# Multi-layer token mixers and feed-forward with streamed split-precision weight products

A Trainium2 kernel in raw Bass, and a series of changes to it. Each change is traced through the code, then its result is given.

The program is traced into four queues (`pe`, `av`, `dv`, `po`) of instructions and semaphore waits, and a further queue streams weights from DRAM. `Stream` loads weight units into three raw buffers, splits each piece into a high and a low part held in five slots, and accumulates three matmuls per 128-row slice into a PSUM bank. `pre_norm` scales the hidden state into `hH` and `hL` and sums its squares; `finish_norm` turns the sums into the reciprocal root `rB`, by which each projection of the hidden state is multiplied as it leaves PSUM. The mixers run projections and the attention or recurrence parts as interleaved Python generators. An instruction queued by `do` or `dma` returns a pair of semaphore and count, and its consumers pass that pair as a wait; `Bank.free` does this for PSUM banks.

## The inputs

The reference program's inputs, by name, type and shape:

~~~text
x: float32 [1, 512, 1024]
w_in: float32 [1, 1024, 3084]
w_out: float32 [1, 1024, 1024]
norm_mix_pre: float32 [1, 1024]
norm_mix_post: float32 [1, 1024]
norm_ffn_pre: float32 [1, 1024]
norm_ffn_post: float32 [1, 1024]
rwkv_mu: float32 [1, 1024]
rwkv_w0: float32 [1, 256]
rwkv_w_up: float32 [1, 64, 256]
rwkv_a0: float32 [1, 256]
rwkv_a_up: float32 [1, 64, 256]
rwkv_g_up: float32 [1, 128, 256]
rwkv_k_k: float32 [1, 256]
rwkv_k_a: float32 [1, 256]
rwkv_r_k: float32 [1, 4, 64]
rwkv_ln_w: float32 [1, 256]
rwkv_ln_b: float32 [1, 256]
mlstm_conv_w: float32 [1, 4, 256]
mlstm_conv_b: float32 [1, 256]
mlstm_b_i: float32 [1, 4]
mlstm_b_f: float32 [1, 4]
mlstm_norm: float32 [1, 256]
swa_sinks: float32 [1, 4]
fox_b_f: float32 [1, 4]
rel_bias: float32 [32, 4]
ffn_w_up: float32 [1, 1024, 5632]
ffn_conv_w: float32 [1, 3, 2816]
ffn_conv_b: float32 [1, 2816]
ffn_w_down: float32 [1, 2816, 1024]
ffn1_norm_2: float32 [1, 1024]
ffn1_w_gate_2: float32 [1, 1024, 2816]
ffn1_w_up_2: float32 [1, 1024, 2816]
ffn1_w_down_2: float32 [1, 2816, 1024]
mix_norm_2: float32 [1, 1024]
w_in_2: float32 [1, 1024, 3088]
w_a2_2: float32 [1, 16, 256]
b_a_2: float32 [1, 256]
gla_out_norm_2: float32 [1, 128]
conv_w_2: float32 [1, 3, 512]
w_out_2: float32 [1, 1024, 1024]
ffn2_norm_2: float32 [1, 1024]
ffn2_w_gate_2: float32 [1, 1024, 2816]
ffn2_w_up_2: float32 [1, 1024, 2816]
ffn2_w_down_2: float32 [1, 2816, 1024]
final_norm_2: float32 [1024]
~~~

## The kernel

This version passes the check below. Parts that the changes do not touch are left out, as marked.

~~~python
import math
from contextlib import ExitStack
import numpy as np
import concourse.bass as bass
from concourse import mybir
F = mybir.dt.float32
R = mybir.dt.float32r
ALU = mybir.AluOpType
ACT = mybir.ActivationFunctionType
AX = mybir.AxisListType
MUL, ADD, SUB, MAX, MIN = ALU.mult, ALU.add, ALU.subtract, ALU.max, ALU.min
T = 512
NEG = -1.0e30
class Queue:
    def __init__(self, nc, ctx, name):
        self.name = name
        self.sem = ctx.enter_context(nc.semaphore("s_" + name))
        self.items, self.n, self.passed = [], 0, {}
    def wait(self, *points):
        for d in points:
            if isinstance(d, list):
                self.wait(*d)
            elif d is not None and self.passed.get(id(d[0]), 0) < d[1]:
                self.passed[id(d[0])] = d[1]
                self.items.append((None, d[0], d[1]))
    def do(self, fn, *points):
        self.n += 1
        self.put(fn, self.sem, 1, *points)
        return (self.sem, self.n)
    def put(self, fn, sem, by, *points):
        self.wait(*points)
        self.items.append((fn, sem, by))
    def quiet(self, fn, *points):
        self.put(fn, None, 0, *points)
    def dma(self, fn, counter, *points):
        counter.n += 16
        self.put(fn, counter.sem, 16, *points)
        return (counter.sem, counter.n)
    def run(self, eng):
        for fn, sem, by in self.items:
            if fn is None:
                eng.wait_ge(sem, by)
            elif sem is None:
                fn(eng)
            else:
                fn(eng).then_inc(sem, by)
class Counter:
    def __init__(self, nc, ctx, name):
        self.sem, self.n = ctx.enter_context(nc.semaphore("d_" + name)), 0
class Bank:
    def __init__(self, nc, ctx, name):
        self.t = ctx.enter_context(nc.psum_tensor(name, [128, 512], F))
        self.free = None
class Banks:
    def __init__(self, banks):
        self.banks, self.i = banks, 0
    def next(self):
        b = self.banks[self.i % len(self.banks)]
        self.i += 1
        return b
class Prog:
    def __init__(self, nc, ctx):
        self.nc, self.ctx = nc, ctx
        self.pe = Queue(nc, ctx, "pe")
        self.av = Queue(nc, ctx, "act")
        self.dv = Queue(nc, ctx, "dve")
        self.po = Queue(nc, ctx, "pool")
        self.count = 0
    def sb(self, ctx, shape, dt=F):
        self.count += 1
        return ctx.enter_context(self.nc.sbuf_tensor(f"t{self.count}", list(shape), dt))
    def counter(self):
        self.count += 1
        return Counter(self.nc, self.ctx, f"c{self.count}")
    def act(self, out, in_, func, *deps, bias=0.0, scale=1.0, accum=None):
        return self.av.do(lambda e: e.activation(out, in_, func, bias=bias, scale=scale,
                                                 **({} if accum is None else {"accum_out": accum})), *deps)
    def copy(self, out, in_, *deps, q=None):
        if q is None or q is self.av:
            return self.av.do(lambda e: e.activation(out, in_, ACT.Copy), *deps)
        return q.do(lambda e: e.tensor_copy(out, in_), *deps)
    def tt(self, out, a, b, op, *deps, q=None):
        return (q or self.dv).do(lambda e: e.tensor_tensor(out, a, b, op), *deps)
    def ts(self, out, a, s1, s2, op0, op1, *deps, q=None):
        if s2 is None:
            return (q or self.dv).do(lambda e: e.tensor_scalar(out, a, s1, None, op0), *deps)
        return (q or self.dv).do(lambda e: e.tensor_scalar(out, a, s1, s2, op0, op1), *deps)
    def stt(self, out, a, s, b, op0, op1, *deps):
        return self.dv.do(lambda e: e.scalar_tensor_tensor(out=out, in0=a, scalar=s, in1=b, op0=op0, op1=op1), *deps)
    def reduce(self, out, in_, op, *deps):
        return self.dv.do(lambda e: e.tensor_reduce(out, in_, AX.X, op), *deps)
    def recip(self, out, in_, *deps):
        return self.dv.do(lambda e: e.reciprocal(out, in_), *deps)
    def scan(self, out, d0, d1, init, op0, op1, *deps):
        return self.dv.do(lambda e: e.tensor_tensor_scan(out, d0, d1, init, op0, op1), *deps)
    def mset(self, out, v, *deps, q=None):
        return (q or self.po).do(lambda e: e.memset(out, v), *deps)
    def mm(self, out, w, x, start, stop, *deps, last=False):
        fn = lambda e: e.matmul(out, w, x, start=start, stop=stop, skip_group_check=True)
        return self.pe.do(fn, *deps) if last else self.pe.quiet(fn, *deps)
    def tr(self, out, in_, ident, *deps, last=False):
        fn = lambda e: e.transpose(out, in_, ident)
        return self.pe.do(fn, *deps) if last else self.pe.quiet(fn, *deps)
RAW, CUT = 3, 5
class Stream:
    def __init__(self, p, ctx, units):
        sem = lambda n: ctx.enter_context(p.nc.semaphore(n))
        self.p, self.units = p, units
        self.raw = [p.sb(ctx, [128, 1024]) for _ in range(RAW)]
        self.hi = [p.sb(ctx, [128, 512], R) for _ in range(CUT)]
        self.lo = [p.sb(ctx, [128, 512], R) for _ in range(CUT)]
        self.s_load = [sem(f"s_load{n}") for n in range(RAW)]
        self.s_head, self.s_tail, self.s_used = sem("s_head"), sem("s_tail"), sem("s_used")
        self.pieces = [(u, h, min(h + 4, nk) - h) for u, (_, nk) in enumerate(units) for h in range(0, nk, 4)]
        self.cut = self.at = 0
    def loads(self, sp, others):
        cut = np.cumsum([(nk + 3) // 4 for _, nk in self.units])
        for u, (src, nk) in enumerate(self.units):
            if u == 1:
                others(sp)
            if u >= RAW:
                sp.wait_ge(self.s_tail, int(cut[u - RAW]))
            sp.dma_start(self.raw[u % RAW][:, 0:nk * 128], src).then_inc(self.s_load[u % RAW], 16)
        for n in range(min(RAW, len(self.units))):
            sp.wait_ge(self.s_load[n], 16 * len(range(n, len(self.units), RAW)))
    def split(self, i):
        u, h, nk = self.pieces[i]
        raw = self.raw[u % RAW][:, h * 128:(h + nk) * 128]
        hi, lo = self.hi[i % CUT][:, 0:nk * 128], self.lo[i % CUT][:, 0:nk * 128]
        self.p.av.put(lambda e: e.activation(hi, raw, ACT.Copy), self.s_head, 1,
                         (self.s_load[u % RAW], 16 * (u // RAW + 1)), (self.s_used, i - CUT + 1))
        self.p.dv.put(lambda e: e.tensor_tensor(lo, raw, hi.bitcast(F), SUB), self.s_tail, 1,
                         (self.s_head, i + 1))
    def product(self, *args):
        g = self.parts(*args)
        while True:
            try:
                next(g)
            except StopIteration as end:
                return end.value
    def parts(self, out, units, xh, xl, *free):
        pe = self.p.pe
        total = sum(self.units[self.pieces[self.at][0] + j][1] for j in range(units))
        k = 0
        while k < total:
            for i in range(self.cut, min(self.at + CUT - 1, len(self.pieces))):
                self.split(i)
                self.cut = i + 1
            i = self.at
            pe.wait((self.s_tail, i + 1), *free)
            nk = self.pieces[i][2]
            for j in range(nk):
                hi = self.hi[i % CUT][:, j * 128:j * 128 + 128]
                lo = self.lo[i % CUT][:, j * 128:j * 128 + 128]
                self.p.mm(out, hi, xh[k], k == 0, False, xl[k][1])
                self.p.mm(out, hi, xl[k][0], False, False)
                if j < nk - 1:
                    self.p.mm(out, lo, xh[k], False, False)
                else:
                    x, stop = xh[k], k == total - 1
                    pe.put(lambda e, lo=lo, x=x, stop=stop: e.matmul(out, lo, x, start=False, stop=stop,
                                                                        skip_group_check=True), self.s_used, 1)
                k += 1
            self.at += 1
            if k < total:
                yield
        return (self.s_used, self.at)
def together(*gens):
    gens = list(gens)
    while gens:
        for g in list(gens):
            try:
                next(g)
            except StopIteration:
                gens.remove(g)
        yield
def drive(gens):
    gens = list(gens)
    while gens:
        for g in list(gens):
            try:
                next(g)
            except StopIteration:
                gens.remove(g)
VEC = ["norm_mix_pre", "norm_mix_post", "norm_ffn_pre", "norm_ffn_post", "rwkv_mu", "rwkv_w0", "rwkv_a0",
# ... lines 186 to 188 left out
WID = {"norm_mix_pre": 8, "norm_mix_post": 8, "norm_ffn_pre": 8, "norm_ffn_post": 8, "rwkv_mu": 8,
# ... lines 190 to 197 left out
NVEC = _at
CST = {"ident": 128, "ones": 128, "bones": 128,
# ... lines 200 to 206 left out
NCST = _at
CA = CPOS["m64"]
CB = CPOS["flip"]
# ... lines 210 to 213 left out
    def put(name, a, off=0):
        c[0:a.shape[0], CPOS[name] + off:CPOS[name] + off + a.shape[1]] = a
# ... lines 216 to 240 left out
def mixer1(p, A, bank, W, pk, cA, col, hH, hL, rB, state, rstd_of, tap):
    ident, ones, bones = (cA[:, CPOS[n]:CPOS[n] + 128] for n in ("ident", "ones", "bones"))
    HALF = [slice(0, 64), slice(64, 128)]
    def four(ap, w=128):
        return ap.rearrange("p (q t) -> p q t", q=4)
    def over(mask, n=4):
        return mask.unsqueeze(1).broadcast_to([128, n, 128])
    def run(xh, xl, fence, scratch, sq, acc):
        ctx = ExitStack()
        tile = lambda w=T: p.sb(ctx, [128, w])
        for q in (p.av, p.dv, p.po):
            q.wait(fence)
        cb = tile(CPOS["onehot"] - CB)
        ups = tile(512)
        ld = p.counter()
        p.av.dma(lambda e: e.dma_start(cb[:, :], A["cst"][:, CB:CPOS["onehot"]]), ld)
        p.av.dma(lambda e: e.dma_start(ups[0:64, 0:256], A["rwkv_w_up"]), ld)
        p.av.dma(lambda e: e.dma_start(ups[64:128, 0:256], A["rwkv_a_up"]), ld)
        cbt = p.av.dma(lambda e: e.dma_start(ups[:, 256:512], A["rwkv_g_up"]), ld)
        for q in (p.pe, p.av, p.dv, p.po):
            q.wait(cbt)
        C = {n: cb[:, CPOS[n] - CB:CPOS[n] - CB + CST[n]] for n in ("flip", "upS", "upI", "loM", "upM0", "neg",
                                                                      "reset128")}
        zp = [tile(T + 3) for _ in range(2)]
        zpf = [p.mset(t[:, 0:3], 0.0) for t in zp]
        par = tile(16)
        mu = pk[:, POS["rwkv_mu"]:POS["rwkv_mu"] + 8]
        p.ts(par[:, 0:8], mu, -1.0, 1.0, MUL, ADD)
        p.ts(par[:, 8:10], pk[:, POS["rwkv_w0"]:POS["rwkv_w0"] + 2], 0.5, None, MUL, None)
        p.ts(par[:, 10:12], pk[:, POS["rwkv_a0"]:POS["rwkv_a0"] + 2], 0.5, None, MUL, None)
        part = p.ts(par[:, 12:14], pk[:, POS["rwkv_k_a"]:POS["rwkv_k_a"] + 2], -1.0, 1.0, MUL, ADD)
        p.av.wait(part)
        p.dv.wait(part)
        pb = Banks([bank[0], bank[1]])
        end, tok, used = {}, {}, {}
        wa, gd = tile(), tile()
        rkv = [[tile() for _ in range(3)] for _ in range(2)]
# ... lines 278 to 282 left out
        VX = tile(4 * 4 * 65)
        PP = tile(1280)
        O = [tile(256) for _ in range(2)]
        TR, UT, hb = tile(), tile(144), tile(1024)
        sm = tile(64)
        Y = {}
        ysf = [tile() for _ in range(4)]
        hl = [None] * 8
        slot = [0]
        def proj():
            def product():
                b = pb.next()
                m = yield from W.parts(b.t[:, :], 1, xh, xl, b.free)
                end["pe"] = m
                return b, m
            def plain(dst, *deps):
                b, m = yield from product()
                b.free = end["rB"] = t = p.tt(dst, b.t[:, :], rB[:, :], MUL, m, state["rB"], *deps)
                return t
            def halves(tiles, *deps):
                b, m = yield from product()
                for a in range(2):
                    t = p.stt(tiles[a][HALF[a], :], b.t[HALF[a], :], 0.125, rB[HALF[a], :], MUL, MUL, m,
                              state["rB"], *deps)
                b.free = end["rB"] = t
                return t
            def padded():
                b, m = yield from product()
                s = slot[0] = 1 - slot[0]
                b.free = end["rB"] = t = p.tt(zp[s][:, 3:], b.t[:, :], rB[:, :], MUL, m, state["rB"], zpf[s])
                return s, t
            def shifted(dst, i):
                s, t = yield from padded()
                a = p.act(dst[:, :], zp[s][:, 3:], ACT.Copy, t, scale=par[:, i:i + 1])
                zpf[s] = t = p.stt(dst[:, :], zp[s][:, 2:T + 2], col("rwkv_mu", i), dst[:, :], MUL, ADD, a)
                return t
# ... lines 319 to 350 left out
            for n in range(2):
# ... lines 352 to 359 left out
                if n == 0:
                    for h in range(4):
                        z = p.mset(mqz[h][:, :], 0.0, used["swa"], q=p.po)
                        tok["mq"] = p.act(mqz[h][32 * h:32 * h + 32, :], dst[32 * h:32 * h + 32, :], ACT.Silu, a, z)
                else:
# ... lines 365 to 369 left out
            for j in range(2):
                t = yield from plain(mo[j][:, :], used["swa"], tok["mq"])
                a = p.act(mo[j][:, :], mo[j][:, :], ACT.Tanh, t, scale=0.5)
                tok["mo", j] = p.ts(mo[j][:, :], mo[j][:, :], 0.5, 0.5, MUL, ADD, a)
                yield
            state["h"] = [end["pe"]] * 8
            state["rB_read"] = end["rB"]
            used["proj"] = end["pe"]
        ab = Banks([bank[4], bank[5], bank[6]])
        tb = bank[7]
        P, PT = [sq[0], sq[1]], [acc, PP]
        pfree, tfree = list(state["sq"]), [state.get("acc_read"), None]
        ofree, count = [None, None], [0]
        def block(i, h, terms, width, vs, vt, v, dst, sink, *deps):
            b = ab.next()
            n = count[0] % 2
            count[0] += 1
            m = None
            for t, (w, x, lo, hi) in enumerate(terms):
                m = p.mm(b.t[:, lo:hi], w, x, t == 0, t == len(terms) - 1, b.free, *deps, last=t == len(terms) - 1)
            s0, s1, s2, s3 = (sm[:, 8 * n + c:8 * n + c + 1] for c in range(4))
            a = p.reduce(s0, b.t[:, 0:width], MAX, m)
            if sink is None:
                a = p.ts(s1, s0, -1.0, None, MUL, None, a)
            else:
                a = p.ts(s1, s0, sink, -1.0, MAX, MUL, a)
            e = p.act(P[n][:, 0:width], b.t[:, 0:width], ACT.Exp, a, pfree[n], bias=s1, accum=s2)
            if sink is not None:
                e2 = p.act(s3, sink, ACT.Exp, a, bias=s1)
                a = p.tt(s2, s2, s3, ADD, e, e2)
            else:
                a = e
            r = p.recip(s2, s2, a)
            yield
            nb = width // 128
            for c in range(nb):
                m = p.tr(tb.t[:, 128 * c:128 * c + 128], P[n][:, 128 * c:128 * c + 128], ident, e, tb.free,
                         last=c == nb - 1)
            pfree[n] = m
            tb.free = c = p.copy(PT[n][:, 0:width], tb.t[:, 0:width], m, tfree[n],
                                 q=p.av if n else p.dv)
            yield
            for k in range(nb):
                m = p.mm(b.t[:, 0:64], PT[n][:, 128 * k:128 * k + 128], v(vs[k]), k == 0, k == nb - 1, c, vt, r,
                         last=k == nb - 1)
            tfree[n] = m
            b.free = p.ts(dst[:, 64 * h:64 * h + 64], b.t[:, 0:64], s2, None, MUL, None, m, r, ofree[i % 2])
            yield
        def turn(i, Yp, *deps):
            for c in range(2):
                m = p.tr(tb.t[:, 128 * c:128 * c + 128], O[i % 2][:, 128 * c:128 * c + 128], ident, tb.free,
                         *deps, last=c == 1)
            ofree[i % 2] = m
            for c in range(2):
                t = p.copy(Yp[c][:, 128 * i:128 * i + 128], tb.t[:, 128 * c:128 * c + 128], m)
            tb.free = t
            return t
        def tokens(src, dst, ready, *deps):
            for n in range(4):
                m = p.tr(tb.t[:, 128 * n:128 * n + 128], src[:, 128 * n:128 * n + 128], ident, ready, tb.free,
                         last=n == 3)
            t = dst(m)
            tb.free = t
            return t
        def attention():
            oh = PP
            l2 = p.counter()
            p.av.dma(lambda e: e.dma_start(oh[0:32, 0:384], A["cst"][0:32, CPOS["onehot"]:CPOS["onehot"] + 384]), l2)
            p.av.dma(lambda e: e.dma_start(oh[0:4, 384:768], A["cst"][0:4, CPOS["negrow"]:CPOS["negrow"] + 384]), l2)
            t = p.av.dma(lambda e: e.dma_start(oh[0:32, 768:772], A["rel_bias"]), l2)
            b = ab.next()
            m = p.mm(b.t[0:4, 0:384], oh[0:32, 768:772], oh[0:32, 0:384], True, True, t, b.free, last=True)
            b.free = t = p.tt(oh[0:4, 384:768], oh[0:4, 384:768], b.t[0:4, 0:384], ADD, m)
            t = p.av.dma(lambda e: e.dma_start(scratch.ap(), oh[0:4, 384:768]), l2, t)
            tfree[1] = t
            while "gates" not in tok:
                yield
            X, G2 = hb[:, 0:T], hb[:, T:2 * T]
# ... lines 448 to 452 left out
            a = p.ts(G2, G2, 1.0, None, ADD, None, a)
            a = p.act(G2, G2, ACT.Ln, a)
            yield
            l = TR
# ... lines 457 to 469 left out
            H = hb
# ... lines 471 to 475 left out
            SV = VX[:, 0:T]
            vt = tokens(sv, lambda m: p.copy(SV, tb.t[:, :], m), tok["sv"])
            def swa_block(i, h):
                s0, width = (0, 128) if i == 0 else (128 * (i - 1), 256)
                kv = h // 2
                q = sqz[h % 2][kv][:, 128 * i:128 * i + 128]
                terms = [(q, sk[:, s0:s0 + width], 0, width),
                         (C["flip"], H[:, 256 * h + 256 - width:256 * h + 256], 0, width)]
                return block(i, h, terms, width, range(s0 // 128, i + 1), vt,
                             lambda n: SV[:, 128 * n + 64 * kv:128 * n + 64 * kv + 64],
                             O[i % 2], col("sinks", h), tok["sq", h % 2], tok["sk"], tH)
# ... lines 487 to 494 left out
            FV = VX[:, 0:1024].rearrange("p (n c) -> p n c", n=4)
# ... lines 496 to 498 left out
            def fox_block(i, h):
                j, a = h // 2, h % 2
                width = 128 * (i + 1)
                terms = [(fqz[j][a][:, 128 * i:128 * i + 128], fk[j][:, 0:width], 0, width),
                         (ident[:, 64 + h:65 + h].broadcast_to([128, 128]), TR[:, 0:width], 0, width),
                         (ident, C["neg"], width - 128, width)]
                return block(i, h, terms, width, range(i + 1), vt, lambda n: FV[:, n, 64 * h:64 * h + 64],
                             O[i % 2], None, tok["fq", j], tok["fk", j], tok["TR"])
# ... lines 507 to 514 left out
            VV = VX[:, :].rearrange("p (n h c) -> p n h c", n=4, h=4)
# ... lines 516 to 521 left out
            OM = hb[:, :].rearrange("p (n c) -> p n c", n=4)
            at = [0, 512, 896, 1152]
            GB, EE = sq[0], [sq[1], acc]
            ef, pf, gf = [foxed, foxed], [foxed] * 4, foxed
            nf = None
            for h in range(4):
# ... lines 528 to 532 left out
                for k in range(4):
                    w = T - 128 * k
                    E = EE[k % 2]
# ... lines 536 to 568 left out
            a = p.ts(sm[:, 32:48], sm[:, 32:48], 1.0 / 64, 1e-6, MUL, ADD, ms)
            a = p.act(sm[:, 32:48], sm[:, 32:48], ACT.Ln, a)
            a = p.act(sm[:, 32:48], sm[:, 32:48], ACT.Exp, a, scale=-0.5)
            for h in range(4):
                dst = OM[:, :, 64 * h:64 * h + 64]
                t = p.tt(dst, dst, sm[:, 32 + 4 * h:36 + 4 * h].unsqueeze(2).broadcast_to([128, 4, 64]), MUL, a)
            yield
            while ("mo", 1) not in tok or "proj" not in used:
                yield
            for j in range(2):
# ... lines 579 to 581 left out
                tb.free = s = p.stt(mo[j][:, :], tb.t[:, :], col("mlstm_norm", j), mo[j][:, :], MUL, MUL, m,
                                    tok["mo", j])
                hl[2 + j] = split_tile(p, hH, hL, 2 + j, mo[j][:, :], s, used["proj"])
                Y[2 + j] = s
            for k in range(4):
                hl[4 + k] = split_tile(p, hH, hL, 4 + k, ysf[k][:, :], Y[4 + k], used["proj"])
            state["sq"] = [gf, ef[0]]
            state["acc_read"] = [pf[0], ef[1], ef[0]]
        rb = Banks([bank[2], bank[3]])
        tmp = [tile() for _ in range(7)]
        Bn = tile()
        KK, RZ = [tile() for _ in range(2)], [tile() for _ in range(2)]
        Vt, Kt, Bt = tile(), tile(), tile()
        NT, QB, QK = tile(), tile(), tile()
        RS, SA, SS = tile(128), tile(128), tile(128)
        al = tile(4)
        def rwkv():
            zz = [p.mset(t[a][HALF[1 - a], :], 0.0, q=p.dv) for t in (KK, RZ) for a in range(2)][-1]
            while ("rkv", 0, 2) not in tok:
                yield
            w = p.act(wa[0:64, :], wa[0:64, :], ACT.Tanh, tok["wa"])
            g = p.act(gd[:, :], gd[:, :], ACT.Tanh, tok["gd"], scale=0.5)
            g = p.ts(gd[:, :], gd[:, :], 0.5, 0.5, MUL, ADD, g)
            old = None
            em = math.exp(-0.5)
            for j in range(2):
                while ("rkv", j, 2) not in tok:
                    yield
                rt, kt, vt = (tok["rkv", j, n] for n in range(3))
                r, k, v = rkv[j]
                a_, Cs, Cc, E, t1, ldt, kk = tmp
                cols = slice(128 * j, 128 * j + 128)
                b = rb.next()
# ... lines 615 to 676 left out
                for g2 in range(2):
                    def masked(lhs, rhs, dst, mask):
                        b = rb.next()
                        for c in range(4):
                            n = slice(256 * g2 + 128 * (c // 2), 256 * g2 + 128 * (c // 2) + 128)
                            m = p.mm(b.t[:, 128 * c:128 * c + 128], lhs(c % 2)[:, n], rhs(c % 2)[:, n], True, True,
                                     b.free, *toks, last=c == 3)
                        b.free = t = p.tt(four(dst[:, :]), four(b.t[:, :]), over(mask), MUL, m, seq, prepped)
                        return t
# ... lines 686 to 727 left out
                    for nn in range(2):
# ... lines 729 to 769 left out
                        yield
                y, c1, c2 = r, tmp[6], tmp[0]
                b = rb.next()
                m = p.mm(b.t[:, :], bones, y[:, :], True, True, ty, b.free, last=True)
                b.free = t = p.stt(y[:, :], b.t[:, :], -1.0 / 64, y[:, :], MUL, ADD, m)
                s = p.act(c1[:, :], y[:, :], ACT.Square, t)
                yield
                b = rb.next()
                m = p.mm(b.t[:, :], bones, c1[:, :], True, True, s, b.free, last=True)
                b.free, x = rstd_of(b.t[:, :], 1.0 / 64, p.eps[:, 1:2], c1[:, :], m, s)
                x = p.tt(y[:, :], y[:, :], c1[:, :], MUL, x)
                x = p.ts(y[:, :], y[:, :], col("rwkv_ln_w", j), col("rwkv_ln_b", j), MUL, ADD, x)
                x = p.tt(y[:, :], y[:, :], v[:, :], ADD, x, tv2, q=p.po)
                yield
                b = rb.next()
                m = p.mm(b.t[:, :], ups[:, 256 + 128 * j:384 + 128 * j], gd[:, :], True, True, g, b.free, last=True)
                b.free = Y[j] = p.tt(y[:, :], b.t[:, :], y[:, :], MUL, m, x)
                old = [(q.sem, q.n) for q in (p.pe, p.dv, p.av, p.po)]
                while "proj" not in used:
                    yield
                hl[j] = split_tile(p, hH, hL, j, y[:, :], Y[j], used["proj"])
# ... lines 791 to 795 left out
def split_tile(p, hH, hL, k, src, *deps):
    a = p.copy(hH[k][:, :], src, *deps)
    return p.tt(hL[k][:, :], src, hH[k][:, :].bitcast(F), SUB, a)
def mixer2(p, A, bank, W, pk, cA, col, hH, hL, rB, state, rstd_of, tap):
    ident, ones = (cA[:, CPOS[n]:CPOS[n] + 128] for n in ("ident", "ones"))
    def run(xh, xl):
# ... lines 802 to 805 left out
        wa = tile(256)
        ld = p.counter()
        p.av.dma(lambda e: e.dma_start(m64[:, :], A["cst"][:, CPOS["m64"]:CPOS["m64"] + 64]), ld, state.get("x_pe"))
        p.av.dma(lambda e: e.dma_start(reset[:, :], A["cst"][:, CPOS["reset64"]:CPOS["reset64"] + T]), ld)
        small = p.av.dma(lambda e: e.dma_start(wa[0:16, :], A["w_a2_2"]), ld)
        z = [tile() for _ in range(13)]
        zt = [None] * 13
        Y = z[9:13] + [tile() for _ in range(4)]
        Yt = [None] * 8
        cu = [tile(T + 2) for _ in range(2)]
        cg, cb = [tile() for _ in range(2)], [tile() for _ in range(2)]
        zero = [p.mset(c[:, 0:2], 0.0, state.get("x_pe")) for c in cu]
        pb = Banks([bank[0], bank[1]])
        end = {}
        def proj():
            def one(dst, *deps):
                b = pb.next()
                m = yield from W.parts(b.t[:, :], 1, xh, xl, b.free)
                b.free = t = p.tt(dst, b.t[:, :], rB[:, :], MUL, m, state["rB"], *deps)
                end["pe"], end["rB"] = m, t
                return t
            for i in range(13):
                zt[i] = yield from one(z[i][:, :])
                yield
            last = [None, None]
            for i in range(4):
                s = i % 2
                tu = yield from one(cu[s][:, 2:], zero[s], last[s])
                yield
                tc = yield from one(cg[s][:, :])
                t = p.tt(cu[s][:, 2:], cu[s][:, 2:], cg[s][:, :], MUL, tu, tc, q=p.po)
                yield
                tb = yield from one(cb[s][:, :], last[s])
                a = p.act(Y[4 + i][:, :], cu[s][:, 2:], ACT.Copy, t, last[s], scale=col("conv_w_2", 8 + i))
                a = p.stt(Y[4 + i][:, :], cu[s][:, 1:T + 1], col("conv_w_2", 4 + i), Y[4 + i][:, :], MUL, ADD, a)
                a = p.stt(Y[4 + i][:, :], cu[s][:, 0:T], col("conv_w_2", i), Y[4 + i][:, :], MUL, ADD, a)
                last[s] = Yt[4 + i] = p.tt(Y[4 + i][:, :], Y[4 + i][:, :], cb[s][:, :], MUL, a, tb, q=p.po)
                yield
            state["h"] = [end["pe"]] * 8
            state["rB_read"] = end["rB"]
            for i in range(4):
# ... lines 847 to 850 left out
        B = [tile() for _ in range(2)]
        D = [tile() for _ in range(2)]
        E = [tile() for _ in range(2)]
        QX, QH = ([[tile() for _ in range(2)] for _ in range(2)] for _ in range(2))
        KH = k
        KX = [tile(2048) for _ in range(2)]
        PT = [tile(1024) for _ in range(2)]
        KT = [[tile() for _ in range(2)] for _ in range(2)]
        VT = [tile(), v[0], v[1], v[2]]
        S = KX
        dec = tile(16)
        def gla():
# ... lines 863 to 895 left out
                def decay(n, a0, a1, clamp):
                    d = p.tt(D4 if n == 0 else D[j][:, 0:8 * n].rearrange("p (c t) -> p c t", c=8), a0, a1, SUB,
                             Bt[j], dfree[j])
                    w = T if n == 0 else 8 * n
                    if clamp:
                        d = p.ts(D[j][:, 0:w], D[j][:, 0:w], 1280.0, None, MIN, None, d, q=p.po)
                    e = p.act(E[j][:, 0:w], D[j][:, 0:w], ACT.Exp, d, efree[j], scale=1.0 / 16)
                    dfree[j] = e
                    return e
# ... lines 905 to 983 left out
            for h in range(4):
                j, hh = h // 2, h % 2
                b = gb.next()
                for c in range(8):
                    o = b.t[:, 64 * c:64 * c + 64]
                    if c:
                        p.mm(o, S[j][:, 128 * c:128 * c + 128], QH[j][hh][:, 64 * c:64 * c + 64], True, False,
                             st[j][c], qh[j], b.free)
                    at = hh * 512 + 64 * c
                    m = p.mm(o, VT[h][:, 128 * (c // 2):128 * (c // 2) + 128], PT[j][:, at:at + 64], c == 0, True,
                             ptt[j], vtt[h], b.free, last=c == 7)
                qs = E[h % 2]
                a = p.act(qs[:, :], b.t[:, :], ACT.Square, m, efree[h % 2])
                b2 = gb.next() if h != 3 else bank[7]
                m2 = p.mm(b2.t[:, :], ones, qs[:, :], True, True, a, b2.free, last=True)
                efree[h % 2] = m2
                rs = D[h % 2]
                b2.free, t = rstd_of(b2.t[:, :], 1.0 / 128, p.eps[:, 0:1], rs[:, :], m2, dfree[h % 2])
                b.free = t = p.stt(B[h % 2][:, :], b.t[:, :], col("gla_out_norm_2"), rs[:, :], MUL, MUL, t,
                                   ob[h - 2] if h >= 2 else None)
                dfree[h % 2] = t
                ob.append(t)
                while zt[9 + h] is None:
                    yield
                sg = p.act(g[h][:, :], g[h][:, :], ACT.Silu, zt[9 + h])
                Yt[h] = p.tt(g[h][:, :], B[h % 2][:, :], g[h][:, :], MUL, t, sg, q=p.po)
                ob[h] = Yt[h]
                yield
        drive([proj(), gla()])
        for h in range(4):
            hl[h] = split_tile(p, hH, hL, h, Y[h][:, :], end["pe"], Yt[h])
        p.tap_y("y2", Y, Yt)
        ctx.close()
        return hl
    return run
def build(nc, A, out, stages=(1, 2, 3, 4, 5, 6), taps=None):
    with ExitStack() as ctx:
        p = Prog(nc, ctx)
        bank = [Bank(nc, ctx, f"bank{i}") for i in range(8)]
        def units_of(w, ks):
            n, _, k, _ = w.shape
            res = []
            for c in range(n):
                for k0 in range(0, k, ks):
                    k1 = min(k0 + ks, k)
                    res.append((w[c, :, k0:k1, :].rearrange("p k c -> p (k c)"), k1 - k0))
            return res
        def pairs(a, b):
            return [x for ab in zip(a, b) for x in ab]
# ... lines 1033 to 1050 left out
        scratch = nc.dram_tensor("bias_rows", (4, 384), F)
# ... lines 1052 to 1054 left out
        W = Stream(p, ctx, units)
# ... lines 1056 to 1059 left out
        def load_x(sp):
            for k in range(8):
                sp.dma_start(first[k][:, :], A["xt"][k * 128:(k + 1) * 128, :]).then_inc(ldx[k].sem, 16)
        xtok = [(c.sem, 16) for c in ldx]
        def col(name, i=0, r=slice(0, 128)):
            return pk[r, POS[name] + i:POS[name] + i + 1]
        for q in (p.dv, p.av, p.po, p.pe):
            q.wait(have)
        p.mset(eps[:, 0:1], 1e-6)
        p.av.wait(p.mset(eps[:, 1:2], 64e-5))
        state = {"rB": None, "h": [None] * 8, "acc": None, "sq": [None, None], "rbank": None}
        rR = []
        def square_in(k, src, *deps):
            q, sum_, last = (p.dv, acc2, "acc2") if k % 2 else (p.po, acc, "acc")
            if k < 2:
                a = state[last] = p.act(sum_[:, :], src, ACT.Square, state.get("acc_read"), *deps)
                return a
            s = sq[k % 2]
            a = p.act(s[:, :], src, ACT.Square, state["sq"][k % 2], *deps)
            state[last] = state["sq"][k % 2] = p.tt(sum_[:, :], sum_[:, :], s[:, :], ADD, a, state[last], q=q)
            return a
        def rstd_of(psum, mean, eps_, dst, ready, old):
            a = p.act(dst, psum, ACT.Ln, ready, old, scale=mean, bias=eps_)
            return a, p.act(dst, dst, ACT.Exp, a, scale=-0.5)
        def finish_norm(b):
            p.act(eps[:, 2:3], eps[:, 0:1], ACT.Ln)
            p.mm(b.t[:, :], ones, acc[:, :], True, False, state["acc"], b.free)
            m = p.mm(b.t[:, :], ones, acc2[:, :], False, True, state["acc2"], last=True)
            state["acc_read"] = m
            b.free, state["rB"] = rstd_of(b.t[:, :], 1.0 / 1024, eps[:, 0:1], rB[:, :], m, state.get("rB_read"))
        def head(k, gain):
            return p.act(hH[k][:, :], xt[k][:, :], ACT.Copy, xtok[k], state["h"][k], scale=col(gain, k))
        def tail(k, gain, a):
            return p.stt(hL[k][:, :], xt[k][:, :], col(gain, k), hH[k][:, :].bitcast(F), MUL, SUB, a)
        def pre_norm(gain, b):
            for k in range(8):
                if made[k] is None:
                    made[k] = tail(k, gain, head(k, gain))
            for k in range(8):
                if not squared[k]:
                    square_in(k, xt[k][:, :], xtok[k])
            finish_norm(b)
            hl = list(made)
            made[:], squared[:] = [None] * 8, [False] * 8
            return [hH[k][:, :] for k in range(8)], [(hL[k][:, :], hl[k]) for k in range(8)]
        made, squared = [None] * 8, [False] * 8
        def ffn(gain, conv, half, post, then):
            xh, xl = pre_norm(gain, bank[7])
            with ExitStack() as fx:
                fH = [p.sb(fx, [128, T], R) for _ in range(22)]
                fL = [p.sb(fx, [128, T], R) for _ in range(22)]
# ... lines 1111 to 1114 left out
                cc = [p.sb(tx, [128, T]) for _ in range(2)]
                uu = [p.sb(tx, [128, T]) for _ in range(2)]
                zero = [p.mset(g[:, 0:off], 0.0, state.get("x_pe")) for g in ga] if conv else [None, None]
                last = [[None] * 3, [None] * 3]
                for f in range(22):
                    s = f % 2
                    bg, bu = bank[2 * s], bank[2 * s + 1]
                    g, c, u = ga[s], cc[s], uu[s]
                    mg = W.product(bg.t[:, :], 1, xh, xl, bg.free)
                    tg = p.tt(g[:, off:], bg.t[:, :], rB[:, :], MUL, mg, state["rB"], last[s][0], zero[s])
                    bg.free = tg
                    if conv:
                        t1 = p.act(c[:, :], g[:, 2:], ACT.Identity, tg, last[s][1],
                                   scale=col("ffn_conv_w", 44 + f), bias=col("ffn_conv_b", f))
                        t2 = p.stt(c[:, :], g[:, 1:T + 1], col("ffn_conv_w", 22 + f), c[:, :], MUL, ADD, t1)
                        t3 = p.stt(c[:, :], g[:, 0:T], col("ffn_conv_w", f), c[:, :], MUL, ADD, t2)
                        last[s][0] = t3
                        t4 = p.act(c[:, :], c[:, :], ACT.Gelu_apprx_tanh, t3)
                    else:
# ... lines 1134 to 1137 left out
                    bu.free = tu
                    tf = p.tt(u[:, :], u[:, :], c[:, :], MUL, tu, t4, q=p.po)
                    th = p.copy(fH[f][:, :], u[:, :], tf)
                    tl = p.tt(fL[f][:, :], u[:, :], fH[f][:, :].bitcast(F), SUB, th, q=p.po)
                    last[s][1], last[s][2] = tf, tl
                    fl.append(tl)
# ... lines 1144 to 1178 left out
        def project_out(post, hl, then):
            xh, xl = [t[:, :] for t in hH], [(hL[k][:, :], hl[k]) for k in range(8)]
            with ExitStack() as yx:
                y = [p.sb(yx, [128, T]) for _ in range(8)] if post else None
                yt = []
                for n in range(8):
                    b = bank[n % 2]
                    m = W.product(b.t[:, :], 1, xh, xl, b.free)
                    if post:
                        square_in(n, b.t[:, :], m)
                        b.free = t = p.act(y[n][:, :], b.t[:, :], ACT.Copy, m, scale=col(post, n))
                        yt.append(t)
                    else:
                        b.free = xtok[n] = p.tt(xt[n][:, :], b.t[:, :], xt[n][:, :], ADD, m, xtok[n])
                        square_in(n, xt[n][:, :], xtok[n])
                        squared[n] = True
                state["h"] = [(m[0], m[1] - 1)] * 4 + [m] * 4
                state["x_pe"] = m
                if post:
                    add_post(then, y, yt, bank[2])
        def done_all():
            return [(q.sem, q.n) for q in (p.pe, p.av, p.dv, p.po)]
        def tap(name, ap, tok):
            if taps is not None and name in taps:
                p.av.dma(lambda e: e.dma_start(taps[name], ap), p.counter(), tok)
        def tap_y(name, Y, Yt):
            if taps is not None and name in taps:
                tapc = p.counter()
                for k in range(8):
                    if Yt[k] is not None:
                        tok = p.av.dma(lambda e, k=k: e.dma_start(taps[name][k * 128:(k + 1) * 128, :], Y[k][:, :]),
                                       tapc, Yt[k])
                for q in (p.pe, p.av, p.dv, p.po):
                    q.wait(tok)
        p.tap_y = tap_y
        M1 = mixer1(p, A, bank, W, pk, cA, col, hH, hL, rB, state, rstd_of, tap)
        M2 = mixer2(p, A, bank, W, pk, cA, col, hH, hL, rB, state, rstd_of, tap)
        p.eps = eps
        if 1 in stages:
            xh, xl = pre_norm("norm_mix_pre", bank[7])
            fence = done_all()
            xctx.close()
            hl = M1(xh, xl, fence, scratch, sq, acc)
            fence = done_all()
            xctx = ExitStack()
            xt[:] = [p.sb(xctx, [128, T]) for _ in range(8)]
            tok, reload = None, p.counter()
            for k in range(8):
                tok = p.av.dma(lambda e, k=k, t=xt[k]: e.dma_start(t[:, :], A["xt"][k * 128:(k + 1) * 128, :]),
                               reload, fence)
            xtok[:] = [tok] * 8
            for q in (p.av, p.dv, p.po):
                q.wait(fence)
            project_out("norm_mix_post", hl, "norm_ffn_pre")
        if 2 in stages:
# ... lines 1234 to 1251 left out
        for k in range(8):
            last = p.av.dma(lambda e, k=k: e.dma_start(out[k * 128:(k + 1) * 128, :], xt[k][:, :]), stored, xtok[k])
        p.av.wait(last)
        xctx.close()
        block = ctx.enter_context(nc.Block())
# ... lines 1257 to 1261 left out
def blocks(w, columns=None):
    import numpy as np
    w = np.asarray(w)
    if columns is not None:
        wide = np.zeros((w.shape[0], len(columns)), w.dtype)
        at = np.array([i for i, c in enumerate(columns) if c >= 0])
        wide[:, at] = w[:, [c for c in columns if c >= 0]]
        w = wide
    k, n = w.shape
    return np.ascontiguousarray(w.reshape(k // 128, 128, n // 128, 128).transpose(2, 1, 0, 3))
def columns_1():
    def block(*starts, w=64):
        return [i for s in starts for i in range(s, s + w)]
    b, c, d = 1024, 1024 + 776, 1024 + 776 + 512
    gates = [-1] * 128
    for h in range(4):
        gates[h] = b + 768 + h
        gates[32 + h] = b + 772 + h
        gates[64 + h] = d + 768 + h
    return (block(768, 896, 0, 256, 512, w=128) + gates + block(c, c + 128, c + 64, c + 192)
            + block(c + 256, c + 384, w=128) + block(128, 384, 640, w=128) + block(d, w=768) + block(b, w=768))
def columns_2():
    cols = [1536 + i for i in range(16)] + [-1] * 112 + list(range(0, 1536))
    for i in range(4):
        for base in (1552, 2576, 2064):
            cols += list(range(base + 128 * i, base + 128 * i + 128))
    return cols
# ... lines 1289 to 1292 left out
    def put(name, a):
        a = np.asarray(a).reshape(-1, 128).T
        vec[:, POS[name]:POS[name] + a.shape[1]] = a
# ... lines 1296 to 1314 left out
def kernel(**inputs):
# ... lines 1316 to 1321 left out
    for name, a in arrays(inputs).items():
        data[f"in_{name}"] = a
        A[name] = nc.dram_tensor(f"in_{name}", a.shape, _mybir.dt.from_np(a.dtype), kind="ExternalInput").ap()
    out = nc.dram_tensor("out_xt", (1024, 512), _mybir.dt.float32, kind="ExternalOutput").ap()
# ... lines 1326 to 1329 left out
~~~

## The check

Each version is built for the chip and then run in the instruction-level simulator with its race detector on. The run must end, and the outputs must be finite and agree with the reference within bounds. A version can fail by a data race (a PSUM bank conflict among them), a semaphore race, a deadlock, NaN or inf, wrong values, a read of memory that it has not written, or a refusal by the build. The simulator fills memory that was never written with NaN and refuses most reads of bytes that still belong to an earlier tile.

## Change 1, to the kernel above

~~~diff
--- before.py
+++ after.py
@@ -123,6 +123,10 @@
             sp.dma_start(self.raw[u % RAW][:, 0:nk * 128], src).then_inc(self.s_load[u % RAW], 16)
         for n in range(min(RAW, len(self.units))):
             sp.wait_ge(self.s_load[n], 16 * len(range(n, len(self.units), RAW)))
+    def ahead(self, n):
+        for i in range(self.cut, min(self.at + n, len(self.pieces))):
+            self.split(i)
+            self.cut = i + 1
     def split(self, i):
         u, h, nk = self.pieces[i]
         raw = self.raw[u % RAW][:, h * 128:(h + nk) * 128]
@@ -143,9 +147,7 @@
         total = sum(self.units[self.pieces[self.at][0] + j][1] for j in range(units))
         k = 0
         while k < total:
-            for i in range(self.cut, min(self.at + CUT - 1, len(self.pieces))):
-                self.split(i)
-                self.cut = i + 1
+            self.ahead(CUT - 1)
             i = self.at
             pe.wait((self.s_tail, i + 1), *free)
             nk = self.pieces[i][2]
@@ -248,8 +250,8 @@
     def run(xh, xl, fence, scratch, sq, acc):
         ctx = ExitStack()
         tile = lambda w=T: p.sb(ctx, [128, w])
-        for q in (p.av, p.dv, p.po):
-            q.wait(fence)
+        tmp = [tile() for _ in range(7)]
+        Bn = tile()
         cb = tile(CPOS["onehot"] - CB)
         ups = tile(512)
         ld = p.counter()
@@ -257,8 +259,6 @@
         p.av.dma(lambda e: e.dma_start(ups[0:64, 0:256], A["rwkv_w_up"]), ld)
         p.av.dma(lambda e: e.dma_start(ups[64:128, 0:256], A["rwkv_a_up"]), ld)
         cbt = p.av.dma(lambda e: e.dma_start(ups[:, 256:512], A["rwkv_g_up"]), ld)
-        for q in (p.pe, p.av, p.dv, p.po):
-            q.wait(cbt)
         C = {n: cb[:, CPOS[n] - CB:CPOS[n] - CB + CST[n]] for n in ("flip", "upS", "upI", "loM", "upM0", "neg",
                                                                       "reset128")}
         zp = [tile(T + 3) for _ in range(2)]
@@ -293,6 +293,8 @@
             def product():
                 b = pb.next()
                 m = yield from W.parts(b.t[:, :], 1, xh, xl, b.free)
+                if not end:
+                    p.rms()
                 end["pe"] = m
                 return b, m
             def plain(dst, *deps):
@@ -378,7 +380,7 @@
         ab = Banks([bank[4], bank[5], bank[6]])
         tb = bank[7]
         P, PT = [sq[0], sq[1]], [acc, PP]
-        pfree, tfree = list(state["sq"]), [state.get("acc_read"), None]
+        pfree, tfree = [None, None], [None, None]
         ofree, count = [None, None], [0]
         def block(i, h, terms, width, vs, vt, v, dst, sink, *deps):
             b = ab.next()
@@ -432,6 +434,11 @@
             tb.free = t
             return t
         def attention():
+            while not end:
+                yield
+            for q in (p.pe, p.dv, p.po):
+                q.wait(cbt)
+            pfree[:], tfree[:] = state["sq"], [state["acc_read"], None]
             oh = PP
             l2 = p.counter()
             p.av.dma(lambda e: e.dma_start(oh[0:32, 0:384], A["cst"][0:32, CPOS["onehot"]:CPOS["onehot"] + 384]), l2)
@@ -588,8 +595,6 @@
             state["sq"] = [gf, ef[0]]
             state["acc_read"] = [pf[0], ef[1], ef[0]]
         rb = Banks([bank[2], bank[3]])
-        tmp = [tile() for _ in range(7)]
-        Bn = tile()
         KK, RZ = [tile() for _ in range(2)], [tile() for _ in range(2)]
         Vt, Kt, Bt = tile(), tile(), tile()
         NT, QB, QK = tile(), tile(), tile()
@@ -599,6 +604,10 @@
             zz = [p.mset(t[a][HALF[1 - a], :], 0.0, q=p.dv) for t in (KK, RZ) for a in range(2)][-1]
             while ("rkv", 0, 2) not in tok:
                 yield
+            for q in (p.pe, p.dv, p.po):
+                q.wait(cbt)
+            for q in (p.av, p.dv, p.po):
+                q.wait(fence)
             w = p.act(wa[0:64, :], wa[0:64, :], ACT.Tanh, tok["wa"])
             g = p.act(gd[:, :], gd[:, :], ACT.Tanh, tok["gd"], scale=0.5)
             g = p.ts(gd[:, :], gd[:, :], 0.5, 0.5, MUL, ADD, g)
@@ -821,6 +830,8 @@
             def one(dst, *deps):
                 b = pb.next()
                 m = yield from W.parts(b.t[:, :], 1, xh, xl, b.free)
+                if not end:
+                    p.rms()
                 b.free = t = p.tt(dst, b.t[:, :], rB[:, :], MUL, m, state["rB"], *deps)
                 end["pe"], end["rB"] = m, t
                 return t
@@ -1098,7 +1109,7 @@
             for k in range(8):
                 if not squared[k]:
                     square_in(k, xt[k][:, :], xtok[k])
-            finish_norm(b)
+            p.rms = lambda: finish_norm(b)
             hl = list(made)
             made[:], squared[:] = [None] * 8, [False] * 8
             return [hH[k][:, :] for k in range(8)], [(hL[k][:, :], hl[k]) for k in range(8)]
@@ -1121,6 +1132,8 @@
                     bg, bu = bank[2 * s], bank[2 * s + 1]
                     g, c, u = ga[s], cc[s], uu[s]
                     mg = W.product(bg.t[:, :], 1, xh, xl, bg.free)
+                    if f == 0:
+                        p.rms()
                     tg = p.tt(g[:, off:], bg.t[:, :], rB[:, :], MUL, mg, state["rB"], last[s][0], zero[s])
                     bg.free = tg
                     if conv:
@@ -1214,6 +1227,7 @@
         M1 = mixer1(p, A, bank, W, pk, cA, col, hH, hL, rB, state, rstd_of, tap)
         M2 = mixer2(p, A, bank, W, pk, cA, col, hH, hL, rB, state, rstd_of, tap)
         p.eps = eps
+        W.ahead(2)
         if 1 in stages:
             xh, xl = pre_norm("norm_mix_pre", bank[7])
             fence = done_all()
~~~

The change defers `finish_norm` until after the first product through `p.rms`, splits two weight pieces earlier, allocates `tmp` and `Bn` first, and moves the `fence` and `cbt` waits. Two things are to be checked: whether every use of `rB`, `bank[7]`, `sq` and `acc` is ordered after the deferred `finish_norm`, and whether only `tmp` and `Bn` occupy bytes of the released `xt`, untouched before `fence`.

`finish_norm` now runs where `p.rms()` is called. In `mixer1`, `product` calls it after the first `W.parts`, while `end` is empty, and `plain`, `halves` and `padded` look up `state["rB"]` only after `product` returns. `one` in `mixer2` and `f == 0` in `ffn` call it ahead of their first `p.tt`. `bank[7]` is guarded by `b.free`, which `finish_norm` waits on and sets again. `attention` spins on `while not end`, then fills `pfree` and `tfree` from `state["sq"]` and `state["acc_read"]`, so `acc` outlives the norm's matmuls.

`xctx.close()` returns the eight `[128, T]` tiles of `xt`, 8 × 2048 = 16384 bytes a partition. The seven tiles of `tmp` and `Bn` are the next eight allocations, of equal size, so `cb`, `ups` and `zp` lie elsewhere. `rwkv` unpacks `tmp` after `q.wait(fence)` on `av`, `dv` and `po`, and `fence` counts the heads, tails and squares that read `xt`. `attention` and `rwkv` both queue the `cbt` wait on `pe`, `dv` and `po`; `av`, which loses it, has no printed activation that reads `cb` or `ups`. The early splits need only loads with `u` below `RAW`, which wait for nothing.

Verdict: it passes the check.

Result: the version passed the check.

## Change 2, on top of change 1

~~~diff
--- before.py
+++ after.py
@@ -293,8 +293,6 @@
             def product():
                 b = pb.next()
                 m = yield from W.parts(b.t[:, :], 1, xh, xl, b.free)
-                if not end:
-                    p.rms()
                 end["pe"] = m
                 return b, m
             def plain(dst, *deps):
@@ -380,7 +378,7 @@
         ab = Banks([bank[4], bank[5], bank[6]])
         tb = bank[7]
         P, PT = [sq[0], sq[1]], [acc, PP]
-        pfree, tfree = [None, None], [None, None]
+        pfree, tfree = list(state["sq"]), [state.get("acc_read"), None]
         ofree, count = [None, None], [0]
         def block(i, h, terms, width, vs, vt, v, dst, sink, *deps):
             b = ab.next()
@@ -434,11 +432,6 @@
             tb.free = t
             return t
         def attention():
-            while not end:
-                yield
-            for q in (p.pe, p.dv, p.po):
-                q.wait(cbt)
-            pfree[:], tfree[:] = state["sq"], [state["acc_read"], None]
             oh = PP
             l2 = p.counter()
             p.av.dma(lambda e: e.dma_start(oh[0:32, 0:384], A["cst"][0:32, CPOS["onehot"]:CPOS["onehot"] + 384]), l2)
~~~

The change removes the `p.rms()` call from `product` in `mixer1`, takes `pfree` and `tfree` from `state` at setup, and drops the initial waits of `attention`. Two things are to be checked: whether `rB` is written, with its token in `state["rB"]`, before the projections multiply by it, and whether the instructions of `attention` that read `cb` are ordered after `cbt`.

In the version it starts from, `pre_norm` does not call `finish_norm` but stores `p.rms = lambda: finish_norm(b)`, and `finish_norm` is the one printed writer of `rB` and, after the initial None, of `state["rB"]`. For the first mixer the stored call was made by `product`. With that line gone, nothing between `pre_norm` and the projections calls it.

The state begins with `"rB": None`, and `Queue.wait` skips a point that is None. The first projection therefore waits for its matmuls `m`, finds no token for the norm, and DVE multiplies the bank by `rB`, whose bytes no instruction has written.

In `attention`, the first instructions read `oh`, ordered by the counter `l2`, and not `cb`. The printed reads of `cb`, such as `C["flip"]`, come after `while "gates" not in tok`, and `rwkv` still queues `q.wait(cbt)` on `pe`, `dv` and `po`. The gates come out of a projection, which `plain`, `halves` and `padded` all scale by `rB`, so the unwritten `rB` is met first. The simulator holds NaN there and the read is of uninitialized memory.

Verdict: it reads memory that it has not written, or goes out of bounds.

Result: the version read memory that it had not written, or went out of bounds.

~~~text
RuntimeError: Attempt to read data for sbuf tensor t19 (id: 24) accessed memory that's uninitialized
~~~

## Change 3, to the kernel above

~~~diff
--- before.py
+++ after.py
@@ -776,7 +776,7 @@
                 yield
                 b = rb.next()
                 m = p.mm(b.t[:, :], bones, c1[:, :], True, True, s, b.free, last=True)
-                b.free, x = rstd_of(b.t[:, :], 1.0 / 64, p.eps[:, 1:2], c1[:, :], m, s)
+                b.free, x = rstd_of(b.t[:, :], 1.0 / 64, 64e-5, c1[:, :], m, s)
                 x = p.tt(y[:, :], y[:, :], c1[:, :], MUL, x)
                 x = p.ts(y[:, :], y[:, :], col("rwkv_ln_w", j), col("rwkv_ln_b", j), MUL, ADD, x)
                 x = p.tt(y[:, :], y[:, :], v[:, :], ADD, x, tv2, q=p.po)
@@ -998,7 +998,7 @@
                 m2 = p.mm(b2.t[:, :], ones, qs[:, :], True, True, a, b2.free, last=True)
                 efree[h % 2] = m2
                 rs = D[h % 2]
-                b2.free, t = rstd_of(b2.t[:, :], 1.0 / 128, p.eps[:, 0:1], rs[:, :], m2, dfree[h % 2])
+                b2.free, t = rstd_of(b2.t[:, :], 1.0 / 128, 1e-6, rs[:, :], m2, dfree[h % 2])
                 b.free = t = p.stt(B[h % 2][:, :], b.t[:, :], col("gla_out_norm_2"), rs[:, :], MUL, MUL, t,
                                    ob[h - 2] if h >= 2 else None)
                 dfree[h % 2] = t
~~~

The change passes the numbers `64e-5` and `1e-6` as the bias in two `rstd_of` calls, in `rwkv` and `gla`, in place of columns of `p.eps`. Two things are to be checked: whether `activation` with `ACT.Ln` builds with each of these numbers as `bias`, and whether each number equals what the replaced column of `eps` holds when that call runs.

`rstd_of` hands `eps_` to `p.act` as `bias` without slicing it, and `p.act` hands it on to `e.activation`. Every call that names no bias already passes the number `0.0` there, and `scale=mean` is a number too. The Trainium skill's page "ScalarE: Activation LUTs" says that an ACTIVATE carries scale and bias either as immediates or as per-partition pointers, applied in one multiply-add before the lookup. So `Ln` takes `64e-5` and `1e-6` in the form that the instruction offers.

`p.mset(eps[:, 0:1], 1e-6)` and `p.mset(eps[:, 1:2], 64e-5)` fill the two columns. The only later printed write to `eps` is the `Ln` in `finish_norm`, into `eps[:, 2:3]`. When `rwkv` and `gla` run, columns 1 and 0 still hold exactly the two numbers now written out.

The synchronization is the same: the `Ln` waits for `m` and `s`, or `m2` and `dfree[h % 2]`, and `rstd_of` still adds two increments on `av`. One SBUF read per call is gone, which leaves no new pair to order.

Verdict: it passes the check.

Result: the version passed the check.
